# A change to a kernel

A Trainium2 kernel in Tile. Each change is traced through the code before it is run; then its result is given, and at the end why.

## The inputs

From the reference program:

~~~python
D_MODEL = 1024
BATCH = 1
SEQ = 512
DEPTH = 2
GRID_W = 64
CTX_LEN = 256
N_MIXERS = 2
NORM_EPS = 1e-6
ATTN_HEADS = 16
ATTN_KV_HEADS = 4
HEAD_DIM = D_MODEL // ATTN_HEADS
ATTN_GROUP = ATTN_HEADS // ATTN_KV_HEADS
Q_WIDTH = ATTN_HEADS * HEAD_DIM
KV_WIDTH = ATTN_KV_HEADS * HEAD_DIM
QKV_WIDTH = Q_WIDTH + 2 * KV_WIDTH
AXIS_DIM = HEAD_DIM // 2
ROPE_THETA = 10000.0
Q_BLOCK = 128
HGRN_WIDTH = D_MODEL
HGRN_EXPAND = 128
HGRN_HEADS = HGRN_WIDTH // HGRN_EXPAND
HGRN_DK = HGRN_EXPAND
HGRN_DV = HGRN_WIDTH // HGRN_HEADS
HGRN_CHUNK = 64
FFN_HIDDEN = ((8 * D_MODEL // 3 + 255) // 256) * 256
N_ATTN_LAYERS = (DEPTH + 1) // 2
N_HGRN_LAYERS = DEPTH // 2
kernel_name = 'hybrid_gqa_hgrn2_adaln_prefix_dit'
_drawn_inputs = setup_inputs
def setup_inputs(seed: int = 0) -> dict:
    key = jax.random.key(seed)
    ks = jax.random.split(key, 19)
    D = D_MODEL
    def nrm(k, shape, scale):
        return jax.random.normal(k, shape, jnp.float32) * scale
    return {
        'x': nrm(ks[0], (BATCH, SEQ, D), 1.0),
        'c': nrm(ks[1], (BATCH, D), 1.0),
        'ctx': nrm(ks[2], (BATCH, CTX_LEN, D), 1.0),
        'c_ctx': nrm(ks[3], (D,), 1.0),
        'ada_w': nrm(ks[4], (DEPTH, D, 6 * D), 0.5 * D ** -0.5),
        'ada_b': nrm(ks[5], (DEPTH, 6 * D), 0.02),
        'norm_mix_w': 1.0 + nrm(ks[6], (DEPTH, D), 0.05),
        'norm_ffn_w': 1.0 + nrm(ks[7], (DEPTH, D), 0.05),
        'attn_w_qkv': nrm(ks[8], (N_ATTN_LAYERS, D, QKV_WIDTH), D ** -0.5),
        'attn_q_norm': 1.0 + nrm(ks[9], (N_ATTN_LAYERS, HEAD_DIM), 0.05),
        'attn_k_norm': 1.0 + nrm(ks[10], (N_ATTN_LAYERS, HEAD_DIM), 0.05),
        'attn_w_o': nrm(ks[11], (N_ATTN_LAYERS, Q_WIDTH, D), Q_WIDTH ** -0.5),
        'hgrn_w_in': nrm(ks[12], (N_HGRN_LAYERS, D, 5 * HGRN_WIDTH), D ** -0.5),
        'hgrn_lb_logits': nrm(ks[13], (DEPTH, HGRN_WIDTH), 0.5),
        'hgrn_out_norm': 1.0 + nrm(ks[14], (N_HGRN_LAYERS, HGRN_WIDTH), 0.05),
        'hgrn_w_o': nrm(ks[15], (N_HGRN_LAYERS, HGRN_WIDTH, D), HGRN_WIDTH ** -0.5),
        'ffn_w_in': nrm(ks[16], (DEPTH, D, 2 * FFN_HIDDEN), D ** -0.5),
        'ffn_w_out': nrm(ks[17], (DEPTH, FFN_HIDDEN, D), FFN_HIDDEN ** -0.5),
        'final_norm_w': 1.0 + nrm(ks[18], (D,), 0.05),
    }
def setup_inputs(seed=0):
    import zlib
    import numpy as np
    out = dict(_drawn_inputs(seed))
    spreads = {}
    factors = {'ctx': 3.822,
     'norm_mix_w': 3.68,
     'attn_q_norm': 8.0,
     'attn_k_norm': 8.0,
     'hgrn_out_norm': 7.002,
     'norm_ffn_w': 3.188}
    for name, (base, spread) in spreads.items():
        noise = np.random.default_rng([zlib.crc32(name.encode()), seed]).standard_normal(out[name].shape)
        drawn = base * np.exp(spread * noise) if base else spread * noise
        out[name] = __import__('jax').numpy.asarray(drawn.astype(out[name].dtype))
    for name, factor in factors.items():
        out[name] = (out[name] * factor).astype(out[name].dtype)
    return out
~~~

## The kernel

This version passes the check below. Parts that the changes do not touch are left out, as marked.

~~~python
from contextlib import ExitStack
import concourse.bass as bass
import concourse.tile as tile
from concourse import mybir
from concourse.masks import make_identity
from concourse._compat import with_exitstack
F32 = mybir.dt.float32
F32R = mybir.dt.float32r
U8 = mybir.dt.uint8
AF = mybir.ActivationFunctionType
ALU = mybir.AluOpType
AX = mybir.AxisListType
PSUM = bass.MemoryType.PSUM
P = 128
D = 1024
KT = D // P
NL = 512
NC = 256
T = NL + NC
NT = T // P
NLT = NL // P
EPS = 1e-6
HEADS = 16
KVH = 4
HD = 64
HID = 2816
GH = 8
PARTS = [
    [(0, 5), (5, 5), (10, 4), (14, 4), (18, 4)],
    [(0, 8), (8, 7), (15, 7)],
]
NJ = HID // P
WARM = 34
# ... lines 34 to 39 stand in the diff
TAIL_BUDGET = (8, 1.6)
LEVELS = [1, 2, 4, 8, 16, 32, 64]
@with_exitstack
def kernel_body(
    ctx: ExitStack,
    tc: tile.TileContext,
    x, c, ctx_in, c_ctx, ada_w, ada_b, norm_mix_w, norm_ffn_w,
# ... lines 47 to 51 left out
):
    nc = tc.nc
    PE, DVE, ACT, POOL = nc.tensor, nc.vector, nc.scalar, nc.gpsimd
    dma = nc.sync.dma_start
    def pool(name, es=None, **kw):
        return (es or ctx).enter_context(tc.tile_pool(name=name, bufs=1, reuse_waits="tile", **kw))
    cst = pool("cst")
# ... lines 59 to 68 left out
    def bank(name):
        return psums["pool"].tile([P, 512], F32, tag="b", bufs=psums["bufs"]["b"], name=name)
    def tbank(name):
        return psums["pool"].tile([P, 512], F32, tag="t", bufs=psums["bufs"]["t"], name=name)
    def split(hi, lo, src, eng=None, hi_eng=None):
# ... lines 74 to 77 left out
        (eng or DVE).tensor_tensor(lo, src, hi.bitcast(F32), op=ALU.subtract)
    def load_split(src, shape, name, eng=None, hi_eng=None):
# ... lines 80 to 88 left out
        raw, hi, lo = get("raw", F32, 4), get("whi", F32R, 3), get("wlo", F32R, 3)
# ... lines 90 to 92 left out
    def mm3(ps, ahi, alo, bhi, blo, first, last, onto=False):
        kw = dict(skip_group_check=True) if onto else {}
        PE.matmul(ps, ahi, bhi, start=first, stop=False, **kw)
        PE.matmul(ps, ahi, blo, start=False, stop=False, **kw)
        PE.matmul(ps, alo, bhi, start=False, stop=last, **kw)
    class Fill:
        def __init__(self):
            self.gens = []
        def add(self, gen):
            self.gens.append(gen)
        def step(self, n=1):
            while n > 0 and self.gens:
                try:
                    next(self.gens[0])
                    n -= 1
                except StopIteration:
                    self.gens.pop(0)
        def run(self, budget):
            self.credit = getattr(self, "credit", 0.0) + budget
            while self.credit > 0 and self.gens:
                try:
                    self.credit -= next(self.gens[0]) or 1.0
                except StopIteration:
                    self.gens.pop(0)
        def drain(self):
            self.credit = 0.0
            while self.gens:
                self.step(1)
    pes = psum_pool(s2=3, b=2)
    ident = cst.tile([P, P], F32, name="ident")
    make_identity(nc, ident)
    ones = cst.tile([P, P], F32, name="ones")
    POOL.memset(ones, 1.0)
    epst = cst.tile([P, 1], F32, name="epst")
# ... lines 127 to 132 stand in the diff
    def nw(which, layer, k):
        i = (0 if which == "mix" else 16) + layer * KT + k
        return cols1[:, i : i + 1]
    def adab(layer, chunk, k):
        return cols1[:, 32 + layer * 48 + chunk * 8 + k :][:, 0:1]
    modc = [cst.tile([P, 6, KT, 2], F32, name=f"modc{l}") for l in range(2)]
    def mcol(layer, chunk, k, v):
        return modc[layer][:, chunk, k, v : v + 1]
    def ada_mm(pa, mv, k):
        for j, m in enumerate(mv):
            PE.matmul(pa[32 * j : 32 * (j + 1)], cpad[:, k], m, start=(k == 0), stop=(k == KT - 1))
    def ada_put(pa, rows, dst, bias, nch, nk):
        n = nch * nk * 32
        w = min(n, P)
        ACT.copy(rows[0:w, 0 : max(n, P)], pa[0:w])
        pt = bank("pta")
        for i in range(0, n, P):
            PE.transpose(pt[:, i : i + w], rows[0:w, i : i + P], ident[0:w, 0:w])
        cols = pt[:, 0:n].rearrange("p (c k r) -> p c k r", c=nch, r=32)[:, :, :, 0:2]
        DVE.tensor_tensor(dst, cols, bias.unsqueeze(3).to_broadcast([P, nch, nk, 2]), op=ALU.add)
    def ada_bias(layer, ch, nch):
        i = 32 + (layer * 6 + ch) * KT
        return cols1[:, i : i + nch * KT].rearrange("p (c k) -> p c k", c=nch)
    def ada_chunk(ch, pa, rows, load):
        pa = (bank("pa") if pa is None else pa)[:, 0:256]
        for k in range(KT):
            raw = load(f"adw{ch}{k}")
            dma(raw, ada_w[0, k * P : (k + 1) * P, ch * D : (ch + 1) * D])
            r4 = raw.rearrange("p (b j n) -> p b j n", b=2, j=4)
# ... lines 162 to 176 stand in the diff
                raw = raws.pop(0)
                for v, a in enumerate(accs):
                    cc = csil[:, v, k : k + 1]
                    if k == 0:
                        DVE.tensor_scalar(a, raw, cc, None, op0=ALU.mult)
                    else:
                        DVE.scalar_tensor_tensor(a, raw, cc, a, op0=ALU.mult, op1=ALU.add)
                    if v == nv - 1 and k + 2 < KT:
# ... lines 185 to 191 stand in the diff
                yield
        yield
# ... lines 194 to 200 stand in the diff
        )
    def ring_raw(name):
        return ring.tile([P, 1024], F32, tag="raw", bufs=4, name=name)
    def sumsq_add(acc, sqp, h, k, first, eng=None, tag="sq", bufs=2, width=T):
# ... lines 205 to 211 left out
    def rstd_cols(pl, acc, n, tag="rc"):
        nt = n // P
        pc = bank("ssq")
        for t in range(nt):
            PE.matmul(pc[:, 2 * t : 2 * t + 2], acc[:, t * P : (t + 1) * P], ones[:, 0:2], start=True, stop=True)
        rc = pl.tile([P, NT], F32, tag=tag, name="rc")[:, :nt]
        DVE.tensor_scalar(rc, pc[:, 0 : 2 * nt].rearrange("p (t v) -> p t v", v=2)[:, :, 0], 1.0 / D, EPS,
                          op0=ALU.mult, op1=ALU.add)
        POOL.tensor_tensor(rc, rc, mhalf.to_broadcast([P, nt]), op=ALU.pow)
        return rc
# ... lines 222 to 226 left out
        ps = bank("rstd")[:, 0:n]
# ... lines 228 to 254 left out
    SP2 = [(0, 0, NL), (1, NL, T)]
    HALVES = [[[(0, 0, 384)], [(0, 384, NL), (1, NL, T)]], [[(0, 0, 256)], [(0, 256, NL)]]]
    SPH = [(0, 0, NL // 2), (0, NL // 2, NL)]
# ... lines 258 to 273 left out
    def row_tile(n, parts, name):
        rt = stp.tile([n, P], F32, name=name)
        at = 0
        for src in parts:
# ... lines 278 to 302 left out
        POOL.tensor_tensor(r, r, mhalf, op=ALU.pow)
        DVE.tensor_scalar(xt[t], xt[t], r, None, op0=ALU.mult)
# ... lines 305 to 311 left out
        groups.append((len(groups), sum(g_[2] for g_ in groups), n))
    def ada_group(gi, k0, n):
# ... lines 314 to 316 left out
        for kk in range(0, KT, per):
            raw = ring_raw(f"adr{gi}{kk}") if n < 4 else xx_tile(f"adr{gi}{kk}")
            for j in range(per):
                r = raw[:, j * wid : (j + 1) * wid]
                dma(r.rearrange("p (c n) -> p c n", c=2), adv[:, kk + j, 0:2, k0 * P : (k0 + n) * P])
                if n <= 2:
                    mv = [r[:, i * P : (i + 1) * P] for i in range(2 * n)]
                else:
                    r4 = r.rearrange("p (c k n) -> p c k n", c=2, k=4)
                    mv = [r4[:, :, i] for i in range(4)]
                ada_mm(pa, mv, kk + j)
            yield
        rows = stp.tile([P, 256], F32, tag="arows", bufs=2, name=f"arows{gi}")
# ... lines 330 to 336 left out
    for g_ in groups:
# ... lines 338 to 342 left out
        ps = s2(f"ptx{k}")
# ... lines 344 to 353 left out
    accs = [s2(f"kv{i}") for i in range(3)]
    acc = [accs[t // 2][:, (t % 2) * 512 : (t % 2) * 512 + 512] for t in range(NT)]
    def kv_load(k0, n):
        src = attn_w_qkv[0, k0 * P : (k0 + n) * P, 1024:1536].rearrange("(a p) n -> p a n", p=P)
# ... lines 358 to 378 left out
    gfill.drain()
# ... lines 380 to 399 left out
    for nm, wsrc, sc in (("k", attn_k_norm, 1.0), ("q", attn_q_norm, HD ** -0.5)):
# ... lines 401 to 405 left out
        sw = qst.tile([P, NLT, HD], F32, name=f"sw{nm}")
        POOL.tensor_tensor(cw, ropec, w.unsqueeze(1).to_broadcast([P, NLT, HD]), op=ALU.mult)
# ... lines 408 to 417 left out
    def qk_norm_rope(src, tp, nm, eng=POOL):
        w, cw, sw = tabs[nm]
        def tmp(tag, bufs=1):
# ... lines 421 to 430 left out
        DVE.tensor_tensor(sa, sr, sr, op=ALU.mult)
        DVE.tensor_tensor(sa, sa, ss, op=ALU.mult)
        DVE.tensor_scalar(sa, sa, -0.5, 1.5, op0=ALU.mult, op1=ALU.add)
        DVE.tensor_tensor(ss, sr, sa, op=ALU.mult)
# ... lines 435 to 454 left out
        DVE.tensor_tensor(r, r, sn, op=ALU.add)
# ... lines 456 to 462 left out
    def k_first(tp):
# ... lines 464 to 469 left out
        def second():
# ... lines 471 to 473 left out
            for i in range(0, len(kds), 2):
                pt = bank("ptk")
# ... lines 476 to 483 left out
                for j in range(2):
                    dst = kTt[:, KVH + j : 2 * KVH : 2, cs]
                    rows = slice(j * HD, (j + 1) * HD)
# ... lines 487 to 489 left out
    def q_first(g, tp, ps):
# ... lines 491 to 495 left out
        def second():
            for tt in range(2):
                pt = bank("ptq")
# ... lines 499 to 517 left out
    for g in range(KVH):
        ws = []
        for i in range(2):
            src = attn_w_qkv[0, 512 * i : 512 * (i + 1), g * 256 : (g + 1) * 256].rearrange("(k p) n -> p k n", p=P)
# ... lines 522 to 542 left out
        ps = s2("sc")
# ... lines 544 to 548 left out
    dfill.drain()
# ... lines 550 to 558 left out
    hT = [hpool.tile([P, T], F32, name=f"hT{k}") for k in range(KT)]
# ... lines 560 to 578 left out
        ps = early.pop((h, t), None)
# ... lines 580 to 589 left out
    def probs_t(h, t, pf, pth, ptl):
        keys = key_tiles(t)
        qs = slice((t % 2) * P, (t % 2) * P + P)
        for i0 in range(0, len(keys), 3):
            n = min(3, len(keys) - i0)
            pt = tbank("pt")
# ... lines 596 to 599 left out
    def pv_prod(h, qg, pth, ptl, ofp):
        g = h // 4
        rows = slice((h % 2) * HD, (h % 2) * HD + HD)
# ... lines 603 to 624 left out
    fill, pfill = Fill(), Fill()
    fill.add(residual_in())
    for ch in (4, 5):
        pfill.add(ada_chunk(ch, None, lambda: ap_.tile([P, T], F32, tag="pf", bufs=4, name="arows"), ring_raw))
    units = [(h, t) for h in range(HEADS) for t in range(NT)]
# ... lines 630 to 670 left out
    fill.drain()
    att.close()
    vvs.close()
    acc_n = pool("accn").tile([P, T], F32, name="acc_n")
# ... lines 675 to 678 left out
    def xbank(name):
        return xpsum.tile([P, 512], F32, tag="x", bufs=6, name=name)
    def wo_last():
        (ws, prs), = lasts
        for half in HALVES[0]:
            a0, e0 = half[0][1], half[-1][2]
            for o in range(KT):
                osl = slice(o * P, (o + 1) * P)
                ps = xbank("wos")
                for i in range(2):
                    mm3(ps[:, 0 : e0 - a0], ws[i][0][:, osl], ws[i][1][:, osl],
                        prs[i][0][:, a0:e0], prs[i][1][:, a0:e0], i == 0, i == 1)
                for v, a, e in half:
                    residual(o, ps[:, a - a0 : e - a0], 0, 2, v, a, e)
                yield
        o4es.close()
    def ffn(layer, only_lat, pre, begin, tail=None):
        n = NL if only_lat else T
        H = n // 2
        spans = SP2[:1] if only_lat else SP2
        halves = HALVES[layer]
        parts = PARTS[layer]
        es = ExitStack()
        fp = pool(f"ffn{layer}", es)
        def operand(m, slot=None):
            return [fp.tile([P, 4, H], F32R, tag=f"x{slot or m}{c}", name=f"x{m}{c}") for c in "hl"]
        xops = {m: operand(m, slot) for m, slot in (("b11", None), ("b21", None), ("b12", "t4"), ("b22", None))}
        a_c = cst.tile([P, KT, 2], F32, name=f"a_ffn{layer}")
        DVE.scalar_tensor_tensor(
            a_c, modc[layer][:, 4], 1.0, cols1[:, 16 + layer * KT :][:, 0:KT].unsqueeze(2).to_broadcast([P, KT, 2]),
# ... lines 709 to 716 stand in the diff
        def gslot(i, dt, name):
            p_ = late_pool[0] if i in (0, 1, 8, 9) else fp
            return p_.tile([P, n], dt, tag=f"g{i}", name=name)
        raws, loads, groups = {}, [], {}
        ringpos = [0, None]
        def load_next():
            key, w, src = loads.pop(0)
            raw = ring.tile([P, 1024], F32, tag="raw", bufs=4, name=f"raw_{key}")[:, :w]
            dma(raw.rearrange("p (k n) -> p k n", n=P), src)
            raws[key] = raw
# ... lines 727 to 729 left out
        def fo_src(p_, o):
            j0, nj = parts[p_]
            return ffn_w_out[layer, j0 * P : (j0 + nj) * P, o * P : (o + 1) * P].rearrange("(k p) n -> p k n", p=P)
# ... lines 733 to 738 left out
        def plain_split(j, i):
            t = ring_tile() if (j, i) != (0, 1) else [
                fp.tile([P, 1024], F32R, tag=f"xt2{c}", name=f"w01{c}") for c in "hl"]
            split(t[0], t[1], raws.pop(("w", j, i)), POOL if j == 0 else DVE)
            w0[j, i] = t
        x = {}
        def xhalf(k, h):
            if k not in x:
                x[k] = gslot(2 + k, F32, f"x{k}")
            a0, e0 = halves[h][0][1], halves[h][-1][2]
            for v, a, e in halves[h]:
                DVE.scalar_tensor_tensor(x[k][:, a:e], hT[k][:, a:e], a_c[:, k, v : v + 1], rst[h][:, a - a0 : e - a0],
                                         op0=ALU.mult, op1=ALU.mult)
                ACT.activation(x[k][:, a:e], x[k][:, a:e], AF.Identity, bias=mcol(layer, 3, k, v))
            xh, xl = xops[("b1" if k < 4 else "b2") + "12"[h]]
            split(xh[:, k % 4], xl[:, k % 4], x[k][:, a0:e0], DVE if k % 2 else POOL)
        def plain(ps, j, i, k, h, first, last):
            hi, lo = w0[j, i]
            xh, xl = xops[("b1" if k < 4 else "b2") + "12"[h]]
            c = slice(k * P, (k + 1) * P)
            if h not in ps:
                ps[h] = xbank("ffi")[:, 0:H]
            mm3(ps[h], hi[:, c], lo[:, c], xh[:, k % 4], xl[:, k % 4], first, last)
        gh, gl = {}, {}
        def hidden_tiles(j):
            p_, jj = next((p_, j - j0) for p_, (j0, nj) in enumerate(parts) if j0 <= j < j0 + nj)
            gh[j] = gslot(2 * jj, F32R, f"gh{jj}")
            gl[j] = gslot(2 * jj + 1, F32R, f"gl{jj}")
        def plain_hidden(j, h, psa, psu):
            c = ctile("c22", 2)
            ACT.activation(c, psa[h], AF.Silu)
            DVE.tensor_tensor(c, psu[h], c, op=ALU.mult)
            split(gh[j][:, h * H : h * H + H], gl[j][:, h * H : h * H + H], c)
# ... lines 772 to 776 left out
        for h in range(2):
            hs = slice(h * H, (h + 1) * H)
            for o in range(KT):
                next(pre)
                sumsq_add(acc_n[:, hs], fp, hT[o][:, hs], o, o == 0, DVE if o % 2 else POOL, tag="adraw", width=512)
                if h == 1 and o == 1:
                    rc[0] = rstd_cols(fp, acc_n[:, 0:H], H, "rc0")
                if h == 1 and o == 3:
                    rst[0] = rstd_psum(ctile("c22", 2), rc[0], H)
                if h == 1 and o >= 5:
                    xhalf(o - 5, 0)
        for _ in pre:
            pass
        late_pool.append(pool(f"ffn{layer}g", es, side="right"))
        ps0 = [{}, {}]
        for k in range(KT):
            if k >= 3:
                xhalf(k, 0)
            if k == 0:
                rc[1] = rstd_cols(fp, acc_n[:, H:n], H, "rc1")
            if k == 5:
                rst[1] = rstd_psum(ctile("c22", 2), rc[1], H)
            for i in range(2):
                plain(ps0[i], 0, i, k, 0, k == 0, k == KT - 1)
        plain_split(1, 0)
# ... lines 802 to 818 stand in the diff
        def blocks(i):
            return x[i][:, 0:H], x[i][:, H:n], x[4 + i][:, 0:H], x[4 + i][:, H:n]
        xops["t1"] = operand("t1")
        xops["t3"] = operand("t3")
        for i in range(4):
            b11, b12, b21, b22 = blocks(i)
            POOL.tensor_tensor(b11, b11, b12, op=ALU.subtract)
            xsplit("t1", i, b11)
        for i in range(4):
# ... lines 828 to 847 stand in the diff
            xh, xl = xops[m]
            for k in range(4):
                c = slice(k * P, (k + 1) * P)
                mm3(ps, hi[:, c], lo[:, c], xh[:, k], xl[:, k], first and k == 0, k == 3, not first)
        def m1(j, g):
            st = S[j] = dict(X=xbank("x")[:, 0:H])
            prod(st["X"], g, "b11", True)
            st["c11"] = ctile("c11", 1)
            ACT.copy(st["c11"], st["X"])
        def m2(j, g):
            st = S[j]
            c, z = st["c11"], xbank("z")[:, 0:H]
            prod(z, g, "b21", True)
# ... lines 861 to 863 left out
        def m5(j, g):
            st = S[j]
            st["Y"] = xbank("y")[:, 0:H]
            prod(st["Y"], g, "t1", True)
            st["c22"] = ctile("c22", 2)
            ACT.activation(st["c22"], st["Y"], AF.Copy, scale=-1.0)
        def m6(j, g):
            st = S[j]
            prod(st["X"], g, "t2", False)
            st["c12"] = ctile("c12", 1)
            ACT.copy(st["c12"], st["X"])
        def m4(j, g):
            z = xbank("w")[:, 0:H]
            prod(z, g, "t4", True)
            c = S[j]["c21"] = ctile("c21", 1)
            ACT.activation(c, z, AF.Copy, scale=-1.0)
        def m3(j, g):
            st = S[j]
            c, y = st["c12"], st["Y"]
            prod(y, g, "b22", False)
            DVE.tensor_tensor(c, y, c, op=ALU.add)
            ACT.activation(y, c, AF.Silu)
        def m7(j, g):
            st = S.pop(j)
            prod(st["X"], g, "t3", False)
            hidden_tiles(j)
            for h, (c, y) in enumerate(((st["c21"], st["Z"]), (st["c22"], st["Y"]))):
                DVE.tensor_tensor(c, c, st["X"], op=ALU.subtract)
# ... lines 892 to 947 stand in the diff
            def block(i, h):
                return lambda: raws["w", j, i][:, 512 * h : 512 * h + 512]
            a11, a12, a21, a22 = block(0, 0), block(0, 1), block(1, 0), block(1, 1)
            def sums():
                sw.append(fp.tile([P, 512], F32, tag="sw", bufs=2, name=f"sw{j}"))
                POOL.tensor_tensor(a11(), a11(), a21(), op=ALU.add)
                POOL.tensor_tensor(a21(), a21(), a22(), op=ALU.add)
                POOL.tensor_tensor(sw[0], a11(), a22(), op=ALU.add)
# ... lines 956 to 972 stand in the diff
                for i in range(2):
                    loads.append((("w", j, i), 1024, pair_src(j, i)))
                pair_units(j)
# ... lines 976 to 982 stand in the diff
            else:
                u["at"] = at
                at += 1
        tiles = {}
        nsplit = [0]
# ... lines 988 to 993 stand in the diff
            split(g[0], g[1], u["src"]())
            u["g"] = g
            nsplit[0] += 1
            if u["after"] is not None:
                u["after"]()
            if u["done"] is not None:
                raws.pop(u["done"])
                if loads:
                    load_next()
        def split_ahead(i):
            while nsplit[0] < len(units) and units[nsplit[0]]["at"] // 2 <= units[i]["at"] // 2 + 2:
# ... lines 1005 to 1008 left out
        for i in range(4):
            b11, b12, b21, b22 = blocks(i)
            DVE.scalar_tensor_tensor(b21, b22, -1.0, b21, op0=ALU.mult, op1=ALU.subtract)
        plain_hidden(1, 1, *ps1)
        xops["t4"] = operand("t4")
        for i in range(4):
            xsplit("t4", i, x[4 + i][:, 0:H])
        begin(fill, fp)
        for i, u in enumerate(units):
            u["pe"](u["g"])
# ... lines 1019 to 1028 stand in the diff
        spans = SP2[:1] if only_lat else SP2
        W = n + 2
        if only_lat:
            msp = [(0, 0, 256), (512, 256, 514)]
        else:
            msp = [(0, 0, 512), (512, 512, 770)]
        cols = [(0, 0, NL, 0), (1, NL, T, 2)][: len(spans)]
        es = ExitStack()
        fp = pool(f"ffn{layer}", es)
# ... lines 1038 to 1041 left out
        a_c = cst.tile([P, KT, 2], F32, name=f"a_ffn{layer}")
# ... lines 1043 to 1047 left out
        DVE.tensor_copy(hi_t[:, :, NL : NL + 2], sh)
        DVE.tensor_tensor(lo_t[:, :, NL : NL + 2], sh, hi_t[:, :, NL : NL + 2].bitcast(F32), op=ALU.subtract)
        for k in range(KT):
            if pre is not None:
                next(pre, None)
            for v, a, e, off in cols:
                ac = a_c[:, k, v : v + 1]
                ACT.activation(hi[k][:, a + off : e + off], hT[k][:, a:e], AF.Copy, scale=ac)
                DVE.scalar_tensor_tensor(lo[k][:, a + off : e + off], hT[k][:, a:e], ac,
                                         hi[k][:, a + off : e + off].bitcast(F32), op0=ALU.mult, op1=ALU.subtract)
        rst = fp.tile([P, W], F32, name="rst")
        POOL.memset(rst[:, NL : NL + 2], 1.0)
        def token_scale():
            acc_o = fp.tile([P, T], F32, tag="gl0", name="acc_o")
            for k in range(KT):
                odd = k % 2
                sumsq_add((acc_o if odd else acc_n)[:, :n], fp, hT[k][:, :n], k, k < 2, POOL if odd else DVE)
            DVE.tensor_tensor(acc_n[:, :n], acc_n[:, :n], acc_o[:, :n], op=ALU.add)
            yield
            rc = rstd_cols(fp, acc_n[:, :n], n)
            yield
            psr = rstd_psum(fp.tile([P, T + 2], F32, tag="ta", bufs=2, name="dg"), rc, n)
# ... lines 1070 to 1077 stand in the diff
            ob = fp.tile([P, NLT, D], F32, name="ob")
        def finish(o, a, e):
            y = fp.tile([P, NL], F32, tag="fy", bufs=2, name="fy")[:, : e - a]
            ACT.activation(y, hT[o][:, a:e], AF.Copy, scale=cols2[:, 40 + o : 41 + o])
            def turn():
                pt = bank("fin")
                for i in range((e - a) // P):
                    PE.transpose(pt[:, i * P : (i + 1) * P], y[:, i * P : (i + 1) * P], ident)
                ACT.copy(ob[:, a // P : e // P, o * P : (o + 1) * P],
                         pt[:, : e - a].rearrange("p (t d) -> p t d", d=P))
            if outs:
                outs.pop()()
            outs.append(turn)
        def store(a, e):
            rc = rstd_cols(fp, acc_n[:, a:e], e - a)
            for i, t in enumerate(range(a // P, e // P)):
                r = rc[:, i : i + 1]
                ACT.activation(ob[:, t, 0:384], ob[:, t, 0:384], AF.Copy, scale=r)
                DVE.tensor_scalar(ob[:, t, 384:D], ob[:, t, 384:D], r, None, op0=ALU.mult)
                (nc.scalar if t % 2 else nc.sync).dma_start(out[0, t * P : (t + 1) * P, :], ob[:, t])
# ... lines 1098 to 1105 left out
        for part, (j0, nj) in enumerate(PARTS[1]):
            gh = [fp.tile([P, n], F32R, tag=f"gh{i}", name=f"gh{part}_{i}") for i in range(nj)]
            gl = [fp.tile([P, n], F32R, tag=f"gl{i}", name=f"gl{part}_{i}") for i in range(nj)]
            def chain(jj, half, mid=None, mid_k=None):
                c0 = half * HID + (j0 + jj) * P
                src = ffn_w_in[layer, :, c0 : c0 + P].rearrange("(k p) n -> p k n", p=P)
                whi, wlo = load_split(src, [P, KT, P], f"fi{layer}_{j0 + jj}_{half}",
                                      POOL if layer == 0 and part == 0 and jj == 0 and half else None)
                ps = s2("ffi")
                for k in range(KT):
                    for o_, a, e in msp:
                        mm3(ps[:, o_ : o_ + e - a], whi[:, k], wlo[:, k], hi[k][:, a:e], lo[k][:, a:e],
# ... lines 1118 to 1121 left out
            def hidden(jj, psa, psu):
                ta = scaled(psa, "ta")
                for v, a, e, off in cols:
                    ACT.activation(ta[:, a + off : e + off], ta[:, a + off : e + off], AF.Silu,
                                   bias=ta[:, NL + v : NL + v + 1])
                tu = scaled(psu, "tu")
                for v, a, e, off in cols:
                    DVE.scalar_tensor_tensor(tu[:, a + off : e + off], tu[:, a + off : e + off],
                                             tu[:, NL + v : NL + v + 1], ta[:, a + off : e + off],
                                             op0=ALU.add, op1=ALU.mult)
                for v, a, e, off in cols:
                    split(gh[jj][:, a:e], gl[jj][:, a:e], tu[:, a + off : e + off])
                fill.step(2)
            prev = None
            for jj in range(nj):
                early = part == 0 and jj <= 1
                psa = chain(jj, 0, ts_gen if early and jj == 1 else None, 5)
                if early and jj == 0:
                    ts_gen = token_scale()
                    next(ts_gen)
                if prev is not None:
                    hidden(*prev)
                prev = (jj, psa, chain(jj, 1, ts_gen if early and jj == 0 else None, KT - 1 if layer == 0 else 6))
            hidden(*prev)
            if part == 0:
                late(fill, fp)
            final = part == len(PARTS[1]) - 1
            def fo_load(o):
                src = ffn_w_out[layer, j0 * P : (j0 + nj) * P, o * P : (o + 1) * P].rearrange(
                    "(k p) n -> p k n", p=P)
                return load_split(src, [P, nj, P], f"fo{layer}_{part}_{o}")
            def fo_chain(o, w, ps, v, a, e):
                for jj in range(nj):
                    mm3(ps, w[0][:, jj], w[1][:, jj], gh[jj][:, a:e], gl[jj][:, a:e], jj == 0, jj == nj - 1)
                residual(o, ps, layer, 5, v, a, e)
                if final:
                    sumsq_add(acc_n[:, a:e], fp, hT[o][:, a:e], o, o == 0)
                    if layer == 1:
                        finish(o, a, e)
            late_o = range(KT - 2 if final else KT, KT)
            for o in range(late_o.start):
                w = fo_load(o)
                wide = s2("ffo") if only_lat and final else None
                for v, a, e in spans:
                    fo_chain(o, w, (bank("ffo") if wide is None else wide)[:, : e - a], v, a, e)
                fill.step(2)
            ws = [fo_load(o) for o in late_o]
            for i, (v, a, e) in enumerate(SPH if only_lat else SP2):
                for o, w in zip(late_o, ws):
                    wide = s2("ffo")
                    fo_chain(o, w, wide[:, : e - a], v, a, e)
                    if layer == 0 and final:
                        tail(fp, i, o)
                    elif final and i == 1 and o == KT - 2:
                        store(0, NL // 2)
                    fill.step(2)
        fill.drain()
        if layer == 1:
            for f in outs:
# ... lines 1181 to 1195 stand in the diff
    lbt = cst.tile([P, 6, GH], F32, name="lbt")
    lb, oml, noml = lbt[:, 3], lbt[:, 4], lbt[:, 5]
    def lower_bounds():
        DVE.tensor_tensor(lbt[:, 0], lbl[:, 0], lbl[:, 1], op=ALU.max)
        for l in range(2):
            DVE.tensor_tensor(lbt[:, 1 + l], lbl[:, l], lbt[:, 0], op=ALU.subtract)
        ACT.activation(lbt[:, 1:3], lbt[:, 1:3], AF.Exp)
        DVE.tensor_tensor(lbt[:, 0], lbt[:, 1], lbt[:, 2], op=ALU.add)
        DVE.reciprocal(lbt[:, 0], lbt[:, 0])
        for l in range(2):
            DVE.tensor_tensor(lbt[:, 1 + l], lbt[:, 1 + l], lbt[:, 0], op=ALU.mult)
        DVE.tensor_tensor(lb, lbt[:, 1], lbt[:, 2], op=ALU.add)
# ... lines 1208 to 1224 stand in the diff
    hop = pool("hgrno")
    hp = pool("hgrn", hg)
    hi, lo = hn_tiles(hp)
    def ctx_rstd():
        rst1[1] = rstd_psum(hp.tile([P, NL], F32, tag="A", bufs=2, name="dg"), rstd_cols(hp, acc_n[:, NL:T], NC), NC)
    modulate(hp, hT, rst1, "mix", 1, hi, lo, SP2, ctx_rstd)
    masks = hp.tile([P, 7, P], U8, name="masks")
    mraw = hp.tile([P, 7, P], F32, tag="S", name="mraw")
    dma(mraw, scan_masks)
    DVE.tensor_copy(masks, mraw)
    def w_in(c0, n, k0, nk, name, eng=None):
        src = hgrn_w_in[0, k0 * P : (k0 + nk) * P, c0 : c0 + n].rearrange("(k p) n -> p k n", p=P)
        return load_split(src, [P, nk, n], name, eng)
# ... lines 1238 to 1290 left out
    def first_head():
        ws = [w_in(c0, P, 0, KT, f"h0{c0}", POOL if c0 else None) for c0 in (0, 2 * D, 3 * D)]
        pss = [s2("h0") for _ in range(3)]
        order = [[(0, 0), (1, 0)], [(1, 1), (2, 0)], [(2, 1)]]
        for step in order:
# ... lines 1296 to 1303 left out
    def scan_head(h):
# ... lines 1305 to 1310 left out
        ps = bank("lv")
# ... lines 1312 to 1318 left out
        for li, b in enumerate(LEVELS):
# ... lines 1320 to 1323 left out
            for ck in range(NLT):
# ... lines 1325 to 1330 left out
                mv = bass.AP(tensor=one.tensor, offset=one.offset, ap=[list(one.ap[0])] + dims)
                PE.matmul(ps[:, cs], kc[:, cs], mv, start=True, stop=True)
            t2 = tot.rearrange("p d (a h) -> p d a h", h=2)
            def scale(eng, dst, half, d, src_half):
# ... lines 1335 to 1351 left out
        order = {0: [4, 5, 0, 1, 2], 1: [5, 4, 3, 2, 1]}
# ... lines 1353 to 1355 left out
        for i0 in range(0, 10, 4):
            part = seq[i0 : i0 + 4]
            pt = bank("ktp")
# ... lines 1359 to 1388 left out
        POOL.tensor_tensor(ss, ss, mhalf.to_broadcast([P, NLT]), op=ALU.pow)
# ... lines 1390 to 1396 left out
        pt = bank("hot")
        for ck in range(NLT):
            PE.transpose(pt[:, ck * P : (ck + 1) * P], on[:, ck], ident)
        wcol = cols2[:, 32 + h : 33 + h]
        oth = hop.tile([P, NL], F32R, tag=f"oth{h % 2}", name="oth")
        otl = hop.tile([P, NL], F32R, tag=f"otl{h % 2}", name="otl")
        ACT.activation(oth, pt, AF.Copy, scale=wcol)
        DVE.scalar_tensor_tensor(otl, pt, wcol, oth.bitcast(F32), op0=ALU.mult, op1=ALU.subtract)
        hv["o", h] = (oth, otl)
    def wo_pair(pr_):
        wo = [load_split(hgrn_w_o[0, k * P : (k + 1) * P, :], [P, D], f"hwo{k}") for k in (2 * pr_, 2 * pr_ + 1)]
        os_ = [hv.pop(("o", 2 * pr_ + i)) for i in range(2)]
        for (_, a, e), o in [(s_, o) for s_ in SP2[:1] for o in range(KT)]:
            osl = slice(o * P, (o + 1) * P)
            ps = s2("hwo")[:, 0 : e - a]
            for i in range(2):
                mm3(ps, wo[i][0][:, osl], wo[i][1][:, osl], os_[i][0][:, a:e], os_[i][1][:, a:e], i == 0, i == 1)
            residual(o, ps, 1, 2, 0, a, e)
            yield 1.3
    NSTEP = 14
    first_head()
    fill = Fill()
# ... lines 1419 to 1424 stand in the diff
        if h % 2 == 0:
            fill.add(gate_proj(h // 2))
            budget += 10.4
            if h >= 2:
                budget += 10.4
        else:
            fill.add(head_proj(h + 1))
            fill.add(pair_proj(h // 2 + 1))
            budget += 15.6
        if h % 2 == 0:
            fill.add(head_proj(h + 1))
        cur = scan_head(h)
# ... lines 1437 to 1442 stand in the diff
                tail = None
# ... lines 1444 to 1450 stand in the diff
    for i in range(2):
        next(sa)
        fill.run(TAIL_BUDGET[0])
        if i == 0:
            for _ in tail:
                pass
    fill.drain()
    fill.add(gate_proj(GH // 2 - 1))
    fill.add(wo_pair(GH // 2 - 2))
    next(sa)
    live = [sb, sa]
    while live:
        for g_ in list(live):
            try:
                next(g_)
            except StopIteration:
                live.remove(g_)
# ... lines 1468 to 1474 stand in the diff
_OUTS = [((1, 512, 1024), 'float32')]
def _tables():
    import numpy as np
    f = np.float32
    pos = np.arange(NL)
# ... lines 1480 to 1490 left out
def kernel(**inputs):
# ... lines 1492 to 1499 left out
    for name, a in every:
        arrays[f"in_{name}_dram"] = a
        args.append(nc.dram_tensor(f"in_{name}_dram", a.shape, _mybir.dt.from_np(a.dtype), kind="ExternalInput").ap())
    for i, (shape, dtype) in enumerate(_OUTS):
        dt = _mybir.dt.from_np(_np.dtype(dtype))
        args.append(nc.dram_tensor(f"out_{i}_dram", shape, dt, kind="ExternalOutput").ap())
# ... lines 1506 to 1510 left out
~~~

## The check

Each version is built for the chip and then run in the instruction-level simulator with its race detector on. The run must end, and the outputs must be finite and agree with the reference within bounds. A version can fail by a data race, a semaphore race, a deadlock, NaN or inf, wrong values, a read of memory that it has not written, or a refusal by the build. The simulator fills memory that was never written with NaN and refuses most reads of bytes that still belong to an earlier tile. Tile gives a tile its slot at its first write; tiles of one tag take their slots in the order in which the code first writes them, while other ready work may be reordered; a deadlock over slots is found when the kernel is built.

## Change 1, to the kernel above

~~~diff
--- before.py
+++ after.py
@@ -34,6 +34,7 @@
 ADA_GROUPS = [2, 2, 4]
 ADA_STEPS = [1, 1, 0, 0]
 KV_STEPS = [(1, 1, 1), (1, 2, 2), (0, 0, 1), (0, 0, 1), (0, 1, 1), (0, 1, 1), (0, 1, 1), (0, 0, 0)]
+LATE = 4
 Q_LAG = 3
 SOFTMAX_LAG = 3
 PV_LAG = 6
@@ -127,6 +128,10 @@
     POOL.memset(epst, EPS)
     mhalf = cst.tile([P, 1], F32, name="mhalf")
     POOL.memset(mhalf, -0.5)
+    fold = cst.tile([P, 32], F32, name="fold")
+    POOL.tensor_tensor(fold, ident[:, 0:32], ident[:, 32:64], op=ALU.add)
+    for i in (64, 96):
+        POOL.tensor_tensor(fold, fold, ident[:, i : i + 32], op=ALU.add)
     cols2 = cst.tile([P, 48], F32, name="cols2")
     cols1 = cst.tile([P, P], F32, name="cols1")
     csil = cst.tile([P, 2, KT], F32, name="csil")
@@ -162,15 +167,26 @@
             ada_mm(pa, [r4[:, :, j] for j in range(4)], k)
             yield
         ada_put(pa, rows(), modc[0][:, ch : ch + 1], ada_bias(0, ch, 1), 1, KT)
-    folds = []
-    def ada_acc(layer, ch, nv, fp):
+    def ada_acc(layer, ch, nv, fp, wide=False):
         part = fp.tile([P, 2, 32], F32, tag="adpart", name=f"adpart{layer}{ch}")
+        def spare(name):
+            return ring_raw(name)[:, 0:512] if wide else fp.tile([P, 512], F32, tag="adraw", bufs=2, name=name)
+        two = []
         def load(hf, k):
-            raw = fp.tile([P, 512], F32, tag="adraw", bufs=2, name=f"adw{layer}{ch}{hf}{k}")
-            dma(raw, ada_w[layer, k * P : (k + 1) * P, ch * D + hf * 512 : ch * D + (hf + 1) * 512])
-            return raw
+            src = ada_w[layer, :, ch * D + hf * 512 : ch * D + (hf + 1) * 512]
+            if not wide:
+                raw = spare(f"adw{layer}{ch}{hf}{k}")
+                dma(raw, src[k * P : (k + 1) * P])
+                return raw
+            if k % 2 == 0:
+                raw = ring_raw(f"adw{layer}{ch}{hf}{k}")
+                dma(raw.rearrange("p (k n) -> p k n", k=2),
+                    src[k * P : (k + 2) * P].rearrange("(k p) n -> p k n", p=P))
+                two.append(raw)
+            return two[-1][:, (k % 2) * 512 : (k % 2) * 512 + 512]
         for hf in range(2):
-            accs = [fp.tile([P, 512], F32, tag=f"adacc{v}", name=f"adacc{layer}{ch}{hf}{v}") for v in range(nv)]
+            accs = [acc_n[:, 0:512] if wide else
+                    fp.tile([P, 512], F32, tag=f"adacc{v}", name=f"adacc{layer}{ch}{hf}{v}") for v in range(nv)]
             raws = [load(hf, 0), load(hf, 1)]
             yield
             for k in range(KT):
@@ -185,7 +201,7 @@
                         raws.append(load(hf, k + 2))
                     yield
             for v, a in enumerate(accs):
-                turned = fp.tile([P, 512], F32, tag="adraw", bufs=2, name=f"adt{layer}{ch}{hf}{v}")
+                turned = spare(f"adt{layer}{ch}{hf}{v}")
                 DVE.transpose(turned, a)
                 DVE.tensor_reduce(part[:, v, 16 * hf : 16 * hf + 16], turned.rearrange("p (j r) -> p j r", r=32),
                                   op=ALU.add, axis=AX.X)
@@ -194,7 +210,7 @@
         pc = bank(f"adc{layer}{ch}")
         mv = part[:, 0:nv].rearrange("p v (k j) -> p j k v", j=4)
         for j in range(4):
-            PE.matmul(pc[32 * j : 32 * (j + 1), 0 : KT * nv], folds[0], mv[:, j], start=True, stop=True)
+            PE.matmul(pc[32 * j : 32 * (j + 1), 0 : KT * nv], fold, mv[:, j], start=True, stop=True)
         DVE.tensor_tensor(
             modc[layer][:, ch, :, 0:nv], pc[:, 0 : KT * nv].rearrange("p (k v) -> p k v", v=nv),
             cols1[:, 32 + layer * 48 + ch * 8 :][:, 0:KT].unsqueeze(2).to_broadcast([P, KT, nv]), op=ALU.add,
@@ -709,8 +725,6 @@
             op0=ALU.add, op1=ALU.mult,
         )
         fill = Fill()
-        if layer == 0:
-            folds.append(fold_tile(fp))
         def ctile(tag, bufs):
             return fp.tile([P, H], F32, tag=tag, bufs=bufs, name=tag)
         late_pool = []
@@ -802,17 +816,20 @@
         hidden_tiles(0)
         ps1 = [{}, {}]
         order = [0, 4, 1, 5, 2, 6, 3, 7]
-        for k in order[:4]:
+        for k in order[:2]:
             xhalf(k, 1)
-        for k in range(KT):
-            plain(ps1[0], 1, 0, k, 0, k == 0, k == KT - 1)
+        plain_split(1, 1)
+        for k in order[2:5]:
+            xhalf(k, 1)
+        for i in range(2):
+            for k in range(KT):
+                plain(ps1[i], 1, i, k, 0, k == 0, k == KT - 1)
         plain_hidden(0, 0, *ps0)
         for k in order:
-            if k not in order[:4]:
+            if k not in order[:5]:
                 xhalf(k, 1)
             for i in range(2):
                 plain(ps0[i], 0, i, k, 1, k == order[0], k == order[-1])
-        plain_split(1, 1)
         def xsplit(m, i, src, eng=DVE):
             xh, xl = xops[m]
             split(xh[:, i], xl[:, i], src, eng)
@@ -828,20 +845,18 @@
             b11, b12, b21, b22 = blocks(i)
             POOL.tensor_tensor(b12, b22, b12, op=ALU.subtract)
             xsplit("t3", i, b12)
-        for k in range(KT):
-            plain(ps1[0], 1, 0, k, 1, k == 0, k == KT - 1)
         plain_hidden(0, 1, *ps0)
         xops["t2"] = operand("t2")
-        for h in range(2):
+        hidden_tiles(1)
+        for i in range(2):
             for k in range(KT):
-                plain(ps1[1], 1, 1, k, h, k == 0, k == KT - 1)
-            if h == 0:
-                for i in range(4):
-                    b11, b12, b21, b22 = blocks(i)
+                plain(ps1[i], 1, i, k, 1, k == 0, k == KT - 1)
+            if i == 0:
+                plain_hidden(1, 0, *ps1)
+                for i_ in range(4):
+                    b11, b12, b21, b22 = blocks(i_)
                     DVE.scalar_tensor_tensor(b22, b11, -1.0, b22, op0=ALU.mult, op1=ALU.subtract)
-                    xsplit("t2", i, b22)
-                hidden_tiles(1)
-                plain_hidden(1, 0, *ps1)
+                    xsplit("t2", i_, b22)
         S = {}
         def prod(ps, g, m, first):
             hi, lo = g
@@ -892,56 +907,42 @@
                 DVE.tensor_tensor(y, c, y, op=ALU.mult)
                 hs = slice(h * H, h * H + H)
                 split(gh[j][:, hs], gl[j][:, hs], y)
-        outs = []
-        if layer == 1:
-            ob = fp.tile([P, NLT, D], F32, name="ob")
-        def finish(o, a, e):
-            y = fp.tile([P, NL], F32, tag="fy", bufs=2, name="fy")[:, : e - a]
-            ACT.activation(y, hT[o][:, a:e], AF.Copy, scale=cols2[:, 40 + o : 41 + o])
-            def turn():
-                pt = bank("fin")
-                for i in range((e - a) // P):
-                    PE.transpose(pt[:, i * P : (i + 1) * P], y[:, i * P : (i + 1) * P], ident)
-                ACT.copy(ob[:, a // P : e // P, o * P : (o + 1) * P],
-                         pt[:, : e - a].rearrange("p (t d) -> p t d", d=P))
-            if outs:
-                outs.pop()()
-            outs.append(turn)
-        def store(a, e):
-            rc_ = rstd_cols(fp, acc_n[:, a:e], e - a)
-            for i, t in enumerate(range(a // P, e // P)):
-                r = rc_[:, i : i + 1]
-                ACT.activation(ob[:, t, 0:384], ob[:, t, 0:384], AF.Copy, scale=r)
-                DVE.tensor_scalar(ob[:, t, 384:D], ob[:, t, 384:D], r, None, op0=ALU.mult)
-                (nc.scalar if t % 2 else nc.sync).dma_start(out[0, t * P : (t + 1) * P, :], ob[:, t])
-        def fo_chain(p_, o, g, ps, v, a, e):
+        def fo_mm(p_, g, ps, a, e, jjs):
             j0, nj = parts[p_]
             hi, lo = g
-            for jj in range(nj):
+            for jj in jjs:
                 c = slice(jj * P, (jj + 1) * P)
                 mm3(ps, hi[:, c], lo[:, c], gh[j0 + jj][:, a:e], gl[j0 + jj][:, a:e], jj == 0, jj == nj - 1)
+        def fo_out(p_, o, ps, v, a, e):
             residual(o, ps, layer, 5, v, a, e)
             if p_ == len(parts) - 1:
                 sumsq_add(acc_n[:, a:e], fp, hT[o][:, a:e], o, o == 0, tag="adraw", width=512)
-                if layer == 1:
-                    finish(o, a, e)
         held = []
         def fo(p_, o, g):
-            final = p_ == len(parts) - 1
-            if final and o == KT - 2:
-                held.append(g)
+            nj = parts[p_][1]
+            if p_ == len(parts) - 1 and o >= LATE:
+                held.append((o, g))
+                runs = [(o, g, spans[0])]
+                if o == KT - 1:
+                    runs += [(o_, g_, spans[1]) for o_, g_ in held]
+                for o_, g_, (v, a, e) in runs:
+                    p = xbank("ffo")[:, : e - a]
+                    fo_mm(p_, g_, p, a, e, range(nj))
+                    if v == 1:
+                        tail(fp, o_)
+                    fo_out(p_, o_, p, v, a, e)
                 return
-            if final and o == KT - 1:
-                for i, (v, a, e) in enumerate(SPH if only_lat else SP2):
-                    for o_, g_ in ((KT - 2, held[0]), (KT - 1, g)):
-                        fo_chain(p_, o_, g_, xbank("ffo")[:, : e - a], v, a, e)
-                        if layer == 0:
-                            tail(fp, i, o_)
-                        elif i == 1 and o_ == KT - 2:
-                            store(0, NL // 2)
+            ps = [xbank("ffo")[:, : e - a] for v, a, e in spans]
+            if o == 0:
+                for jjs in (range(nj - 1), (nj - 1,)):
+                    for (v, a, e), p in zip(spans, ps):
+                        fo_mm(p_, g, p, a, e, jjs)
+                for (v, a, e), p in zip(spans, ps):
+                    fo_out(p_, o, p, v, a, e)
                 return
-            for v, a, e in spans:
-                fo_chain(p_, o, g, (xbank if final else bank)("ffo")[:, : e - a], v, a, e)
+            for (v, a, e), p in zip(spans, ps):
+                fo_mm(p_, g, p, a, e, range(nj))
+                fo_out(p_, o, p, v, a, e)
         units = []
         def pair_units(j):
             sw = []
@@ -956,17 +957,20 @@
             def sum4():
                 POOL.tensor_tensor(a12(), a12(), sw[0], op=ALU.add)
             rows = [
-                (a11, m1, 1, sums), (a12, m2, 0, sum4), (a21, m5, 1, None), (lambda: sw[0], m6, 1, None),
-                (a22, m4, 1, None), (a12, m3, 0, None), (a11, m7, 0, None),
+                (a11, m1, sums), (a12, m2, sum4), (a21, m5, None), (lambda: sw[0], m6, None),
+                (a22, m4, None), (a12, m3, None), (a11, m7, None),
             ]
-            for i, (src, fn, steps, after) in enumerate(rows):
+            for i, (src, fn, after) in enumerate(rows):
                 done = {4: ("w", j, 1), 6: ("w", j, 0)}.get(i)
-                units.append(dict(w=512, after=after, src=src, pe=lambda g, fn=fn: fn(j, g), steps=steps, done=done))
+                units.append(dict(own=None, w=512, after=after, src=src, pe=lambda g, fn=fn: fn(j, g), steps=0, done=done))
         def fo_units(p_):
             nj = parts[p_][1]
             for o in range(KT):
                 loads.append((("fo", p_, o), nj * P, fo_src(p_, o)))
-                units.append(dict(w=nj * P, after=None, src=lambda o=o: raws["fo", p_, o],
+                own = None
+                if p_ == len(parts) - 1 and o >= LATE:
+                    own = ("t1", "t3")[(o - LATE) // 3], (o - LATE) % 3 * 512
+                units.append(dict(own=own, w=nj * P, after=None, src=lambda o=o: raws["fo", p_, o],
                                   pe=lambda g, o=o: fo(p_, o, g), steps=2, done=("fo", p_, o)))
         for p_, (j0, nj) in enumerate(parts):
             for j in range(max(j0, 2), j0 + nj):
@@ -976,7 +980,9 @@
             fo_units(p_)
         at = 0
         for u in units:
-            if u["w"] > 512:
+            if u["own"]:
+                u["at"] = at - 1
+            elif u["w"] > 512:
                 at += at % 2
                 u["at"] = at
                 at += 2
@@ -988,6 +994,10 @@
         def split_next():
             u = units[nsplit[0]]
             ti, off = u["at"] // 2, (u["at"] % 2) * 512
+            if u["own"]:
+                ti, off = u["own"]
+                if ti not in tiles:
+                    tiles[ti] = [fp.tile([P, 3 * 512], F32R, tag=f"x{ti}{c}", name=f"fo{ti}{c}") for c in "hl"]
             if ti not in tiles:
                 tiles[ti] = ring_tile()
             g = [t[:, off : off + u["w"]] for t in tiles[ti]]
@@ -1019,10 +1029,6 @@
             split_ahead(min(i + 1, len(units) - 1))
             fill.step(u["steps"])
         fill.drain()
-        if layer == 1:
-            for f in outs:
-                f()
-            store(NL // 2, NL)
         es.close()
     def ffn_plain(layer, only_lat, begin, late, pre=None, tail=None):
         n = NL if only_lat else T
@@ -1070,8 +1076,6 @@
             ACT.copy(rst[:, 0:n], psr)
             yield
         fill = Fill()
-        if layer == 0:
-            folds.append(fold_tile(fp))
         begin(fill, fp)
         outs = []
         if layer == 1:
@@ -1181,15 +1185,9 @@
                 f()
             store(NL // 2, NL)
         es.close()
-    def fold_tile(fp):
-        fold = fp.tile([P, 32], F32, name="fold")
-        POOL.tensor_tensor(fold, ident[:, 0:32], ident[:, 32:64], op=ALU.add)
-        for i in (64, 96):
-            POOL.tensor_tensor(fold, fold, ident[:, i : i + 32], op=ALU.add)
-        return fold
-    def ada_ffn(layer, ch, fp):
+    def ada_ffn(layer, ch, fp, wide=False):
         nv = 2 if layer == 0 or ch < 2 else 1
-        yield from ada_acc(layer, ch, nv, fp)
+        yield from ada_acc(layer, ch, nv, fp, wide)
         if nv == 1:
             POOL.memset(modc[layer][:, ch, :, 1], 0.0)
     lbl = cols2[:, 16:32].rearrange("p (l h) -> p l h", l=2)
@@ -1208,17 +1206,19 @@
         DVE.tensor_tensor(lb, lb, lbt[:, 1], op=ALU.subtract)
         DVE.tensor_scalar(oml, lb, -1.0, 1.0, op0=ALU.mult, op1=ALU.add)
         DVE.tensor_scalar(noml, oml, -1.0, None, op0=ALU.mult)
-    def ada_last(fill, fp):
+    def ada_mix(fill, fp):
         lower_bounds()
-        for ch in range(6):
+        for ch in range(2):
             fill.add(ada_ffn(1, ch, fp))
+    def ada_gate(fill, fp):
+        fill.add(ada_ffn(1, 5, fp))
     rst1 = [None, None]
-    def norm_tail(fp, i, o):
-        if (i, o) == (1, KT - 2):
+    def norm_tail(fp, o):
+        if o == LATE + 1:
             rst1.append(rstd_cols(fp, acc_n[:, :NL], NL))
-        elif (i, o) == (1, KT - 1):
+        elif o == KT - 1:
             rst1[0] = rstd_psum(fp.tile([P, 512], F32, tag="adraw", bufs=2, name="dg"), rst1.pop(), NL)
-    ffn(0, False, wo_last(), ada_last, tail=norm_tail)
+    ffn(0, False, wo_last(), ada_mix, tail=norm_tail)
     xes.close()
     psums["s2"] = pool("psums2", space=PSUM)
     hg = ExitStack()
@@ -1419,6 +1419,9 @@
     fill.add(pair_proj(0))
     fill.drain()
     tail = None
+    afill = Fill()
+    for ch in (2, 3, 4):
+        afill.add(ada_ffn(1, ch, hp, True))
     for h in range(GH - 2):
         fill = Fill()
         budget = 20.8
@@ -1437,6 +1440,7 @@
         for i in range(NSTEP - 2):
             next(cur)
             fill.run(budget / (NSTEP - 2))
+            afill.step(1)
             if i == 2 and tail is not None:
                 for _ in tail:
                     pass
@@ -1444,7 +1448,11 @@
                 if h % 2 == 0:
                     fill.add(wo_pair(h // 2 - 1))
         fill.drain()
+        if h == 1:
+            while len(afill.gens) > 2:
+                afill.step(1)
         tail = cur
+    afill.drain()
     sa, sb = scan_head(GH - 2), scan_head(GH - 1)
     fill = Fill()
     fill.add(head_proj(GH - 1))
@@ -1468,7 +1476,7 @@
         fill.run(TAIL_BUDGET[1])
     fill.drain()
     hg.close()
-    ffn_plain(1, True, lambda fill, fp: None, lambda fill, fp: None, wo_pair(GH // 2 - 1))
+    ffn_plain(1, True, ada_gate, lambda fill, fp: None, wo_pair(GH // 2 - 1))
 _INS = ['x', 'c', 'ctx', 'c_ctx', 'ada_w', 'ada_b', 'norm_mix_w', 'norm_ffn_w', 'attn_w_qkv',
         'attn_q_norm', 'attn_k_norm', 'attn_w_o', 'hgrn_w_in', 'hgrn_lb_logits', 'hgrn_out_norm',
         'hgrn_w_o', 'ffn_w_in', 'ffn_w_out', 'final_norm_w']
~~~

### Trace

1. Hunks in order.
 - `LATE = 4`. `fold` becomes a `cst` tile, 128 B per partition.
 - `ada_acc` gains `wide`: loads go through the `raw` ring (4 bufs), the accumulator is `acc_n[:, 0:512]`, and the transpose target comes from `spare`.
 - The matmul takes `fold` in place of `folds[0]`.
 - `ffn`: `plain_split(1, 1)` and the `ps1[1]` h=0 products move earlier. `plain_hidden(1, 0)` now precedes the `t2` sums.
 - The layer 1 output code leaves `ffn`. `fo` becomes `fo_mm`/`fo_out`, all on `xbank`, and defers span 1 for o = 4..7.
 - Units gain `own`, on tags `xt1*`/`xt3*`. Pair units have steps 0.
 - `ada_mix` keeps chunks 0 and 1. Chunks 2, 3, 4 go to `afill` in the scan, and chunk 5 goes to `ffn_plain` through `ada_gate`.
 - `norm_tail` is keyed on `o`.

2. `fold`. It is written by POOL from `ident` and `fold`, all in SBUF, right after `mhalf`. `make_identity` comes earlier in the program, and the first matmul reader is far later. The bytes have a writer under that name.

3. Wide loads. `load(hf, 0)` takes a ring tile, and `load(hf, 1)` returns its columns 512:1024. At k=0 `load(hf, 2)` appends a new tile to `two`; at k=1 `load(hf, 3)` slices that same tile. At k=5 the slice for k=7 belongs to the tile loaded at k=4. Each slice names the right rows.
 The generator holds at most two ring tiles across yields, and four slots leave room for loads that are split at once. Chunks 2..4 of layer 1 have nv = 1, so a single accumulator in `acc_n` does not collide with itself. `ctx_rstd` reads `acc_n[:, NL:T]`, which is disjoint, and `token_scale` restarts `acc_n` after `afill.drain()`. This closes.

4. `x` PSUM tag, 6 bufs. `ps0` h=0 takes two banks and `ps1` h=0 takes two, making four. `plain_hidden(0, 0)` reads two of them and `ps0` h=1 takes two. After `plain_hidden(0, 1)` two remain; `ps1[0]` h=1 makes three, then `plain_hidden(1, 0)` frees two. The peak is below six even if the evacuations lag. Weights `w00`, `w10`, `w11` are live together. The body of `ring_tile` is left out; the window `// 2 + 2` in `split_ahead` already spans three such tiles.

5. Does `gh[1]` overwrite `x[0]`? `hidden_tiles(1)` names `gslot(2)` and `gslot(3)`, the tags of `x[0]` and `x[1]`. The first write is in `plain_hidden(1, 0, *ps1)`, ahead of `DVE.scalar_tensor_tensor(b22, b11, ...)`, which still reads `x[0]`. The slot is given at first write and must wait for that reader. The reader needs `x[0]` and `x[4]` only, neither of which depends on `gh[1]`. It is ready work and may go first, so no cycle forms.

6. `own` tiles. `[P, 3 * 512]` is 1536 elements, and `operand` is 4 × 384 = 1536: equal bytes on the same tag. o = 4, 5, 6 use `t1` at offsets 0, 512, 1024, and o = 7 uses `t3` at 0. The width 4 × 128 = 512 fits. A split ahead of the last `m7` waits for `m7` to release `t3`; `m7` needs an operand split earlier, so there is no cycle.

7. `fo`, final part. For o = 4..6 only span 0 runs. At o = 7 span 0 runs, then span 1 for 4, 5, 6, 7. `tail` at o_=5 calls `rstd_cols(acc_n[:, :NL])`, after all eight span 0 sums. At o_=7 `rst1.pop()` returns that result. At o = 0 two groups are open in two different banks, each with its own start; per the Trainium skill's PSUM page a `first_mm` clears only its own bank, so neither destroys the other.

8. Fill count in `ffn(0)`. A chunk with nv = 2 yields 2 × (1 + 16 + 2) + 1 = 39 times, so two chunks give 78. The fo units give 5 × 8 × 2 = 80 steps, and `fill.drain()` follows. Chunks 0 and 1 are therefore written before `modulate`. While the generator holds both `adraw` slots, `sumsq_add` waits for DVE reads that are independent of it. No cycle forms.

9. Chunk 2 is read by `residual(o, ps, 1, 2, ...)` in `wo_pair`, first added at h = 2. After h = 1 the loop `while len(afill.gens) > 2` runs the first generator to its end, including the write of `modc`. Chunks 3 and 4 finish by `afill.drain()`. These close.

10. Chunk 5: is `modc[1][:, 5]` written before the first `residual(o, ps, layer, 5, v, a, e)` of `ffn_plain(1, ...)`? `ada_gate` only does `fill.add(ada_ffn(1, 5, fp))`. With nv = 1 the generator yields, per hf, 1 + 8 + 1 = 10. Two halves plus the closing `yield` make 21. The matmul on `fold` and the `DVE.tensor_tensor` into `modc[layer][:, ch, :, 0:nv]` run on the 22nd `next`.

11. Steps available: the printed ones before the first fo chain are the `fill.step(2)` in `hidden`. Part 0 of `PARTS[1]` is (0, 8). `hidden(*prev)` runs for jj = 1..7 and once after the loop, 8 times, which is 16 steps. `late(fill, fp)` is an empty lambda and nothing drains. After 16 steps the generator stands in hf = 1 with 6 yields taken.
 Then `fo_load(0)` and `fo_chain(0, ...)` issue `residual` for chunk 5. Steps reach 18 after o = 0, 20 after o = 1 and 22 after o = 2. The write is therefore issued after the residuals of o = 0, 1 and 2.

12. Could another writer cover those bytes? In the old code `ada_last` wrote all six chunks inside `ffn(0)`. Now `ada_mix` covers 0 and 1, and `afill` covers 2, 3, 4. `POOL.memset(modc[layer][:, ch, :, 1], 0.0)` fills only v = 1 of its own chunk, and later still. Dependencies follow program order, so the later write waits behind the early read. `modc1` sits in `cst`, and chunk 5 has no writer before. The bodies of `residual` and of `scaled` are left out; the printed arguments name layer 1, chunk 5, and no printed line adds a step.

13. Space. `ffn_plain` gains `adraw` 4096 B, `adacc0` 2048 B and `adpart` 256 B. The total cannot be formed from the printed lines.

14. Weighing. The slot waits in steps 5, 6 and 8 resolve through ready work. Step 11 is certain on every schedule: the gate column for o = 0..2 is read with nothing ever stored there. That memory holds the NaN fill. The expected failure is a read of never-written memory; only an unseen step in the omitted lines would avert it.

Verdict before the run: it reads memory that it has not written, or goes out of bounds (chance of passing: 14 in 100).

### Result

The version read memory that it had not written, or went out of bounds.

~~~text
RuntimeError: Attempt to read data for sbuf tensor modc1_83 (id: 15) accessed memory that's uninitialized
~~~

## Trying a fix

Steps 10 to 12 found this: `modc1_83` is `modc[1]`, whose chunk 5 is still unwritten when `residual` reads it for o = 0. Draining through `late`, after part 0's `hidden` and before `fo_load(0)`, supplies the missing `next` calls and keeps `ada_gate` overlapped.

~~~diff
--- before.py
+++ after.py
@@ -1477,5 +1477,5 @@
     fill.drain()
     hg.close()
-    ffn_plain(1, True, ada_gate, lambda fill, fp: None, wo_pair(GH // 2 - 1))
+    ffn_plain(1, True, ada_gate, lambda fill, fp: fill.drain(), wo_pair(GH // 2 - 1))
 _INS = ['x', 'c', 'ctx', 'c_ctx', 'ada_w', 'ada_b', 'norm_mix_w', 'norm_ffn_w', 'attn_w_qkv',
         'attn_q_norm', 'attn_k_norm', 'attn_w_o', 'hgrn_w_in', 'hgrn_lb_logits', 'hgrn_out_norm',
~~~

After the 16 steps, `fill.drain()` makes the remaining calls, so the 22nd `next` writes chunk 5 and the memset follows before any `residual` names it. No tile is added, so the space total stays as built. The remaining loads rotate through two `adraw` slots with independent DVE readers. The build already passed; the remaining risk is a race or wrong value that the first stop hid, for instance in left-out lines that use `acc_n`. Chance of passing: 88 in 100.

The patched version passed the check.

The run confirms that a write of chunk 5 ahead of `fo_load(0)` clears the message, and the check found no second fault behind it; the patched version was not run on a chip. This is a cure. The last six `next` calls are no longer interleaved with the output chains. "The remaining loads" overstates: after 16 steps one load is left, for k = 7, then the transpose target. That `residual` reads at o = 0 rests on its left-out body.

## Why change 1 failed

A store must precede its first read in program order. Tile orders conflicting accesses to one tile as the code issues them, so it cannot bring a later write forward to an earlier reader. The rule comes from the code and the message. Before the change, all six chunks were written in `ffn(0)`, which ended in `fill.drain()`. A chip would scale three residual blocks by whatever SBUF held, so it is harmed too (not run).

The trace in hindsight. The cause was reached in steps 10 to 12. Step 11 decided it, and its counts hold on recount.

Step 4 is false in "The peak is below six even if the evacuations lag": `ps0` h=0, `ps1` h=0 and `ps0` h=1 take two banks each, so the lagging peak is six, exactly the six bufs.

Step 9 is false in saying that the `while len(afill.gens) > 2` loop runs the first generator to its end. `afill.step(1)` is called 12 times per head, so 24 steps are issued by the end of h = 1, and the 22nd `next` has already written chunk 2. The loop is only a guard, and the conclusion of step 9 stands.

The result settles step 12's doubt about an unseen writer or step. Step 12 rested partly on the left-out body of `residual`, step 4 on that of `ring_tile`; step 13 left the space total open. The patched version has the same tiles and passed, so the space, slot and bank questions of steps 4, 5, 6, 8 and 13 end without a build refusal. Step 14 named no second fault, and the passing run showed none.

To carry over. When a producer moves into a generator advanced by a step budget, count its yields against the steps issued before the first consumer. Where those steps do not carry it past its last yield to the write, a drain or enough further steps must stand before that consumer; a drain only at the end comes too late.
